# A change to a kernel

A Trainium2 kernel in raw Bass. Each change is traced through the code before it is run; then its result is given, and at the end why.

## The inputs

From the reference program:

~~~python
D_MODEL = 1024
BATCH = 1
SEQ = 512
DEPTH = 1
SSM_WIDTH = D_MODEL // 2
SSM_GROUP = 16
SSM_GROUPS = SSM_WIDTH // SSM_GROUP
SSM_STATE = 64
DT_MIN = 1e-3
DT_MAX = 1e-1
MLA_HEADS = 8
MLA_NOPE = 64
MLA_ROPE = 32
MLA_V = 64
MLA_Q_LORA = 384
MLA_KV_LORA = 256
ROPE_THETA = 10000.0
Q_BLOCK = 128
N_BRANCHES = 2
IN_SPLITS = [SSM_WIDTH,
             SSM_WIDTH + MLA_Q_LORA,
             SSM_WIDTH + MLA_Q_LORA + MLA_KV_LORA,
             SSM_WIDTH + MLA_Q_LORA + MLA_KV_LORA + MLA_ROPE]
IN_WIDTH = SSM_WIDTH + MLA_Q_LORA + MLA_KV_LORA + MLA_ROPE + N_BRANCHES * D_MODEL
MEM_TOKENS = 256
MEM_HEADS = 4
MEM_HEAD_DIM = D_MODEL // MEM_HEADS
PEER_HEADS = 8
PEER_N_KEYS = 128
PEER_EXPERTS = PEER_N_KEYS * PEER_N_KEYS
PEER_KEY_DIM = 256
PEER_HALF = PEER_KEY_DIM // 2
PEER_TOPK = 16
PEER_TOKEN_BLOCK = 128
NORM_EPS = 1e-6
kernel_name = "hybrid_s5_mla_peer_encoder"
~~~

The reference program's inputs, by name, type and shape:

~~~text
x: float32 [1, 512, 1024]
mem: float32 [1, 256, 1024]
positions: int32 [1, 512]
g_mix: float32 [1, 1024]
w_in: float32 [1, 1024, 3232]
b_gate: float32 [1, 2048]
ssm_lam_re: float32 [1, 2, 32, 64]
ssm_lam_im: float32 [1, 2, 32, 64]
ssm_log_dt: float32 [1, 2, 32]
ssm_b_re: float32 [1, 2, 32, 64, 16]
ssm_b_im: float32 [1, 2, 32, 64, 16]
ssm_c_re: float32 [1, 2, 32, 16, 64]
ssm_c_im: float32 [1, 2, 32, 16, 64]
ssm_d: float32 [1, 512]
w_ssm_glu: float32 [1, 512, 2048]
g_q_lora: float32 [1, 384]
w_uq: float32 [1, 384, 768]
g_kv_lora: float32 [1, 256]
w_ukv: float32 [1, 256, 1024]
w_mla_o: float32 [1, 512, 1024]
w_out: float32 [1, 1024, 1024]
g_mem_q: float32 [1, 1024]
g_mem_kv: float32 [1, 1024]
w_mem_q: float32 [1, 1024, 1024]
w_mem_kv: float32 [1, 1024, 2048]
w_mem_o: float32 [1, 1024, 1024]
g_peer: float32 [1, 1024]
w_peer_q: float32 [1, 1024, 2048]
peer_sub_keys: float32 [1, 8, 2, 128, 128]
peer_u: float32 [1, 16384, 1024]
peer_v: float32 [1, 16384, 1024]
g_final: float32 [1024]
~~~

## The kernel

This version passes the check below. Parts that the changes do not touch are left out, as marked.

~~~python
import math
from contextlib import ExitStack
import numpy as np
import concourse.bass as bass
import concourse.mybir as mybir
F32 = mybir.dt.float32
F32R = mybir.dt.float32r
I32 = mybir.dt.int32
U32 = mybir.dt.uint32
ALU = mybir.AluOpType
ACT = mybir.ActivationFunctionType
AX = mybir.AxisListType
P = 128
T, D = 512, 1024
NT, KD = T // P, D // P
EPS = 1e-6
SW, G, CG = 512, 32, 16
# ... lines 18 to 20 left out
GB = 8
NB = G // GB
NH, NOPE, ROPE, HV = 8, 64, 32, 64
QL, KVL = 384, 256
QD = NOPE + ROPE
MT, MH, MD = 256, 4, 256
PH, NK, KH, TOPK = 8, 128, 128, 16
NHS = 2 * PH
NG = NT * PH
VEC = {}
# ... lines 31 to 45 left out
SLOTS = 3
TOPK_STEPS = 25
SLAB = 2048
URING, VRING = 12, 12
# ... lines 50 to 64 left out
def psum_jobs():
# ... lines 66 to 98 left out
    def attend(i):
# ... lines 100 to 104 left out
        if i >= 3 and (i - 3) % NT == NT - 1:
            k += [("Om", (i - 3) // NT, d) for d in range(2)]
        return k
    for m in range(KD):
        j.append(("Qm", m))
        if m >= 2:
# ... lines 111 to 120 stand in the diff
    u = []
    for i in range(KD):
        u += [(("gs", i), [("gs", i)], False), (("gm", i), [("gm", i)], False),
              (("glu", i), [("val", i), ("gate", i)], False), (("mla", i), [("mla", i)], False)]
    u += [(("out", n), [("out", n, 0), ("out", n, 1)], True) for n in range(4)]
# ... lines 126 to 132 stand in the diff
         (("c", 0), ("cq", 1)), (("c", 1), ("ckv", 0)), (("c", 2), ("kr",)),
         (("ukv",), ("K", NH - 2))]
    for i in range(KD):
        s.append((("gates", i), ("split", "gm", i)))
        s.append((("mix", i), ("split", "mla", i)))
# ... lines 138 to 144 stand in the diff
    return w[:, lo:hi].rearrange("(k p) n -> p k n", p=P)
def encoder_layer(nc, x, mem, positions, g_mix, w_in, b_gate, ssm_lam_re, ssm_lam_im, ssm_log_dt,
                  ssm_b_re, ssm_b_im, ssm_c_re, ssm_c_im, ssm_d, w_ssm_glu, g_q_lora, w_uq,
                  g_kv_lora, w_ukv, w_mla_o, w_out, g_mem_q, g_mem_kv, w_mem_q, w_mem_kv, w_mem_o,
                  g_peer, w_peer_q, peer_sub_keys, peer_u, peer_v, g_final, consts, out):
    ctx = ExitStack()
    with ctx:
        def sb(name, *shape, dt=F32):
            return ctx.enter_context(nc.sbuf_tensor(name, list(shape), dt))
        def sem(name):
            return ctx.enter_context(nc.semaphore(name))
# ... lines 156 to 162 left out
        H = sb("H", P, NT, D)
# ... lines 164 to 167 left out
        XN, XNr = shared("XN", NT * D, "XNr")
        FTm, FTr = shared("FT", KD * T, "FTr")
        FT = FTm[:, :].rearrange("p (k t) -> p k t", k=KD)
        slabs = sb("slabs", P, SLOTS * SLAB)
        WS, WSr = shared("WS", 2 * SLAB, "WSr")
        R, Rr = shared("R", 28416, "Rr")
        xn = XN[:, :].rearrange("p (t d) -> p t d", t=NT)
        def reg(lo, *shape, base=R, parts=P):
            n = int(np.prod(shape))
            v = base[0:parts, lo:lo + n]
            names = "abcd"[:len(shape)]
            if len(shape) > 1:
                v = v.rearrange(f"p ({' '.join(names)}) -> p {' '.join(names)}",
                                **dict(zip(names, shape)))
            return v
# ... lines 183 to 225 left out
        lat = [reg(21504, T), reg(22016, T)]
        latsq = Hf[:, 0:5 * T].rearrange("p (k t) -> p k t", k=5)
        mixtmp = [[reg(16384 + 512 * (5 * q + i), T) for i in range(5)] for q in range(2)]
        mixTs = [reg(12288, KD, T, base=Rr), reg(4608, KD, T, base=Rr)]
        memx = reg(0, 2, D)
        memTs = [reg(26368, KD, MT, base=Rr), reg(22528, KD, MT, base=Rr)]
# ... lines 232 to 240 stand in the diff
        keysT = reg(20992, NHS, NK)
# ... lines 242 to 248 stand in the diff
        prod = reg(25088, D)
        sc1, cand1 = reg(26112, NK), reg(26368, TOPK * TOPK)
# ... lines 251 to 263 left out
        gate = [reg(27712 + TOPK * i, TOPK) for i in range(2)]
        wgt = [reg(27744 + TOPK * i, TOPK) for i in range(2)]
# ... lines 266 to 272 stand in the diff
        slab_in = [sem(f"slab_in{i}") for i in range(SLOTS)]
        ld_u = [sem(f"ld_u{i}") for i in range(URING)]
        ld_v = [sem(f"ld_v{i}") for i in range(VRING)]
        d_cst, d_vec, d_par, d_ssm = [sem(n) for n in ("d_cst", "d_vec", "d_par", "d_ssm")]
# ... lines 277 to 283 stand in the diff
        args_done, trig_done, table_done = [sem(n) for n in ("args_done", "trig_done", "table_done")]
        vb_done, ext_done, w_done, s_done, yg_done, pow_done = [
            sem(n) for n in ("vb_done", "ext_done", "w_done", "s_done", "yg_done", "pow_done")]
        decay_set, scanned = sem("decay_set"), sem("scanned")
        lat_sq, lat_var, lat_std, lat_done = [sem(n) for n in ("lat_sq", "lat_var", "lat_std", "lat_done")]
        rope_arg, rope_sin, kr_done, qk_done = [sem(n) for n in ("rope_arg", "rope_sin", "kr_done", "qk_done")]
        negmax, p_done = sem("negmax"), sem("p_done")
        mix_done = sem("mix_done")
        x_hi, f_hi, f_lo = sem("x_hi"), sem("f_hi"), sem("f_lo")
        w_hi, w_lo = sem("w_hi"), sem("w_lo")
        mnegmax, mp_done = sem("mnegmax"), sem("mp_done")
        qw_in, q_filled, q_copied, s_filled, s_copied = [
            sem(n) for n in ("qw_in", "q_filled", "q_copied", "s_filled", "s_copied")]
        idx_ready, gates_neg, gates_exp = [sem(n) for n in ("idx_ready", "gates_neg", "gates_exp")]
        dots, gelu_done, w_ready, diag_done, v_summed = [
            sem(n) for n in ("dots", "gelu_done", "w_ready", "diag_done", "v_summed")]
        acc_taken, final_done = sem("acc_taken"), sem("final_done")
        xg_done = sem("xg_done")
# ... lines 302 to 312 left out
        def await_full(eng, key):
            b, n = place[key]
            eng.wait_ge(filled[b], n + 1)
            return ps[b]
        def empty(key):
            return drained[place[key][0]]
        def await_drained(eng, key):
            b, n = place[key]
            eng.wait_ge(drained[b], n + 1)
        plan = slab_plan()
        slab_no = {k: i for i, (k, _) in enumerate(plan)}
        def slab(key, *shape):
            s = (slab_no[key] % SLOTS) * SLAB
            n = int(np.prod(shape))
            return slabs[:, s:s + n].rearrange("p (k n) -> p k n", k=shape[0])
        def slab_parts(key):
# ... lines 329 to 331 left out
            if kind == "c" and key[1] < 2:
                lo = SW + 256 * key[1]
                return [(slab(key, 8, 256), rows(w_in, lo, lo + 256))]
            if kind == "c":
                lo = SW + 512
# ... lines 337 to 339 left out
                for i in range(2):
                    at = 128 + 64 * i
# ... lines 342 to 350 left out
            if kind == "mix":
                lo = P * key[1]
# ... lines 353 to 356 left out
            if kind == "gates":
                lo = SW + QL + KVL + ROPE + 128 * key[1]
# ... lines 359 to 361 left out
            w, lo = {"out": (w_out, 0), "mk": (w_mem_kv, 0), "mv": (w_mem_kv, D), "mq": (w_mem_q, 0),
# ... lines 363 to 369 left out
        def await_slab(pe, key):
            n = slab_no[key]
            pe.wait_ge(slab_in[n % SLOTS], slab_need[n])
        units = split_units()
        unit_no = {k: i for i, (k, _, _) in enumerate(units)}
        def unit(key):
# ... lines 376 to 386 left out
            no = unit_no[key]
            if whole:
                base, at, step = (FTr, WSr)[no % 2], 0, SLAB
            else:
                base, at, step = WSr, SLAB * (no % 2), SLAB // 2
            return src, [base[:, at + step * q:at + step * q + n].rearrange("p (k n) -> p k n", k=src.shape[1])
                         for q in range(2)]
        def unit_slab(key):
            kind, i = key
            return {"glu": ("mix", i), "mla": ("mix", i), "gs": ("gates", i), "gm": ("gates", i),
                    "mq": ("mq", i // 2)}.get(kind, key)
        def await_place(eng, no):
            key, _, whole = units[no]
            if no == 0:
                return
            if key == ("out", 0):
                await_full(eng, ("gm", KD - 1))
            elif whole != units[no - 1][2] or key == ("out", 1):
                await_full(eng, units[no - 1 - (key == ("out", 1))][1][-1])
# ... lines 406 to 414 stand in the diff
        def _(sp):
            sp.dma_start(cst[:, :], consts).then_inc(d_cst, 16)
            for i, w in enumerate((ssm_lam_re, ssm_lam_im)):
                sp.dma_start(parrow[i].rearrange("g (d p) -> g d p", d=2),
                             w[0].rearrange("d g p -> g d p")).then_inc(d_par, 16)
            sp.dma_start(dtrow, ssm_log_dt[0].rearrange("d g -> g d"), allow_slow_non_contiguous=True).then_inc(d_par, 16)
            sp.dma_start(drow[:, 0:CG], ssm_d[0].rearrange("(g c) -> g c", g=G)).then_inc(d_par, 16)
            for t in range(NT):
                sp.dma_start(xn[:, t, :], x[0, P * t:P * t + P, :]).then_inc(d_x[t], 16)
            for name, w in (("g_mix", g_mix), ("g_mem_q", g_mem_q), ("g_mem_kv", g_mem_kv),
                            ("g_peer", g_peer), ("b_gate", b_gate), ("g_q_lora", g_q_lora),
                            ("g_kv_lora", g_kv_lora)):
                lo, n = VEC[name]
                sp.dma_start(vecrow[lo:lo + n, :], w[0].rearrange("(k p) -> k p", p=P)).then_inc(d_vec, 16)
            def load_slab(n):
                key = plan[n][0]
                if n >= SLOTS:
                    last = plan[n - SLOTS][1]
                    if last[0] == "split":
                        sp.wait_ge(w_lo, unit_no[last[1:]] + 1)
                    else:
                        await_full(sp, last)
                for dst, src in slab_parts(key):
                    sp.dma_start(dst, src).then_inc(slab_in[n % SLOTS], 16)
# ... lines 439 to 442 left out
            for q in range(NB):
                await_drained(sp, ("D", q, NB - 1))
                if q:
                    await_full(sp, ("Y", q - 1))
# ... lines 447 to 452 left out
            await_full(sp, ("Y", NB - 1))
            for k in range(3):
                src = w_uq[P * k:P * k + P, :].rearrange("p (h n) -> p h n", h=NH)
                sp.dma_start(wuq[:, k, :, 0:QD], src).then_inc(d_wuq, 16)
                sp.dma_start(wuq[:, k, :, QD:QD + 16], src[:, :, NOPE + 16:QD]).then_inc(d_wuq, 16)
                sp.dma_start(wuq[:, k, :, QD + 16:P], src[:, :, NOPE:NOPE + 16]).then_inc(d_wuq, 16)
            sp.dma_start(posb, positions[0].partition_broadcast(P)).then_inc(d_pos, 16)
            sp.dma_start(H[:, :, :], x[0].rearrange("(t p) d -> p t d", p=P)).then_inc(d_res, 16)
            for n in range(6, len(plan)):
                if plan[n][0] == ("mk", 0):
                    sp.wait_ge(mix_done, KD)
                    sp.dma_start(memx, mem[0].rearrange("(t p) d -> p t d", p=P)).then_inc(d_mem, 16)
                    sp.dma_start(keyraw, peer_sub_keys[0].rearrange("h s n d -> n (h s) d")).then_inc(d_key, 16)
                if plan[n][0] == ("mo", 1):
# ... lines 467 to 482 stand in the diff
            for t in range(NT):
                sp.wait_ge(final_done, t + 1)
                sp.dma_start(out[0, P * t:P * t + P, :], xn[:, t, :]).then_inc(d_out, 16)
            sp.wait_ge(d_out, 16 * NT)
        NORMS = (NT, 2, NT, NT, NT)
        before = [sum(NORMS[:k]) for k in range(6)]
        PARTS = [(0, (0, 1, 2, 3)), (1, (0, 1)), (2, (0, 1)), (2, (2, 3)), (3, (0,)), (3, (1,)), (3, (2, 3))]
# ... lines 490 to 492 left out
        def _(act):
# ... lines 494 to 498 left out
            def copy_out(key, dst, src, scale=1.0):
                act.activation(dst, src, ACT.Copy, scale=scale).then_inc(empty(key), 1)
            def squares(part, src, scratch, kind=None):
                k, tiles = PARTS[part]
# ... lines 503 to 511 left out
                lo, hi = 16 * k + tiles[0], 16 * k + tiles[-1] + 1
                act.activation(stat[:, 8 + lo:8 + hi], stat[:, 4 + lo:4 + hi], ACT.Sqrt).then_inc(std_done, 1)
            def high(key, dst, src, scale=1.0):
                act.activation(dst, src, ACT.Copy, scale=scale).then_inc(x_hi, 1)
            def split(no):
                if no >= len(units):
                    return
                src, (hi, lo) = unit(units[no][0])
                await_slab(act, unit_slab(units[no][0]))
                await_place(act, no)
                act.activation(hi, src, ACT.Copy).then_inc(w_hi, 1)
# ... lines 523 to 680 left out
            for i in range(KD):
# ... lines 682 to 684 left out
                for n, kind in enumerate(("gs", "gm")):
                    b = await_full(act, (kind, i))
                    c = VEC["b_gate"][0] + KD * n + i
                    act.activation(s[1 + n], b[:, :], ACT.Sigmoid,
                                   bias=vec[:, c:c + 1]).then_inc(empty((kind, i)), 1)
                    split(4 * i + 2 + n)
                b = await_full(act, ("gate", i))
                act.activation(s[0], b[:, :], ACT.Sigmoid).then_inc(empty(("gate", i)), 1)
# ... lines 693 to 706 left out
            split(unit_no[("mq", 0)])
            split(unit_no[("mq", 1)])
            for q in range(4):
                b = await_full(act, ("keyT", q))
                copy_out(("keyT", q), keysT[:, 4 * q:4 * q + 4, :].rearrange("p k n -> p (k n)"), b[:, :])
            features("g_mem_q", "hT", hTs[0], T, parts=True)
# ... lines 713 to 726 stand in the diff
                b = await_full(act, ("Qm", m))
                copy_out(("Qm", m), QmT[:, m, :], b[:, :])
                if m + 2 < KD:
                    split(unit_no[("mq", m + 2)])
                if m >= 2:
                    attend(2 * m - 4)
# ... lines 733 to 740 stand in the diff
                    c = VEC["g_peer"][0] + n
                    ins = act.activation(FT[:, n, P * t:P * t + P], b[:, P * n:P * n + P], ACT.Copy, scale=vec[:, c:c + 1])
                ins.then_inc(empty(("p0", t, 0)), 1)
# ... lines 744 to 758 stand in the diff
                    copy_out(("pT", k), FT[:, k, 2 * P:T], b[:, 2 * P:T], scale=vec[:, c:c + 1])
            def queries_out(h, s, first=False):
                act.wait_ge(q_filled, h * 2 + (s + 1))
                if not first:
                    act.wait_ge(s_filled, h * 2 + (s - 1))
                cols = slice(2 * P if first else 0, T)
                act.activation(qhs[s][:, cols], ps[4 + s][:, cols], ACT.Copy).then_inc(q_copied, 1)
            def gate_exponentials(g):
                act.wait_ge(gates_neg, g + 1)
                act.activation(ex, cv, ACT.Exp, bias=nmx, accum_out=esum).then_inc(gates_exp, 1)
            def gelu_of(g):
                act.wait_ge(dots, (g + 1) * TOPK)
                act.activation(gel, act_row, ACT.Gelu_apprx_tanh).then_inc(gelu_done, 1)
            def diagonals(g, t, first=False, slots=range(TOPK)):
                act.wait_ge(w_ready, g + 1)
                for s in slots:
                    if not first:
                        act.wait_ge(v_summed, g * TOPK + (s - DRING + 1))
# ... lines 777 to 783 stand in the diff
                    if not last or t < 2:
                        gate_exponentials(g + 2)
                    if last and t == NT - 1:
                        diagonals(g, t)
# ... lines 788 to 805 stand in the diff
            head(PH - 1, last=True)
            final_root(2)
            final_root(3)
        @block.vector
        def _(dve):
# ... lines 811 to 821 left out
            def low(key, dst, src, hi, scale=None):
                highs[0] += 1
                dve.wait_ge(x_hi, highs[0])
                if scale is None:
                    ins = dve.tensor_tensor(dst, src, hi, ALU.subtract)
                else:
                    ins = dve.scalar_tensor_tensor(dst, src, scale, hi, ALU.mult, ALU.subtract)
                ins.then_inc(empty(key), 1)
# ... lines 830 to 834 left out
            def split(no):
                if no >= len(units):
                    return
                src, (hi, lo) = unit(units[no][0])
                await_slab(dve, unit_slab(units[no][0]))
                await_place(dve, no)
                dve.wait_ge(w_hi, no + 1)
                dve.tensor_tensor(lo, src, hi, ALU.subtract).then_inc(w_lo, 1)
            def normalise(part, src, dst):
                k, tiles = PARTS[part]
                lo, hi = 16 * k + tiles[0], 16 * k + tiles[-1] + 1
# ... lines 846 to 903 left out
            for r in range(2):
                px, py = 34 + 8 * r, 50 + 8 * r
                base = 16 + 9 * r
# ... lines 907 to 957 left out
            def scaled_latents(k):
                first, n, src, name = ((0, 2, ckvT, "g_kv_lora"), (2, 3, cqT, "g_q_lora"))[k]
# ... lines 960 to 1111 left out
            for n in range(4):
                b = await_full(dve, ("Km", n))
                dve.tensor_copy(KmT[:, 2 * n:2 * n + 2, :].rearrange("p m t -> p (m t)"), b[:, :]).then_inc(empty(("Km", n)), 1)
                split(unit_no[("mk", 0)] + n + 2)
            for n in range(4):
                b = await_full(dve, ("Vm", n))
                dve.tensor_copy(Vm[:, :, 256 * n:256 * n + 256],
                                b[:, :].rearrange("p (t n) -> p t n", t=2)).then_inc(empty(("Vm", n)), 1)
                split(unit_no[("mv", 0)] + n + 2)
            low_features("g_mem_q", "hT", hTs, T)
            def attend(i):
# ... lines 1123 to 1126 left out
                if 2 <= i < MH * NT + 2:
                    h, qt = divmod(i - 2, NT)
                    b = await_full(dve, ("PTm", i - 2))
                    if h >= 2:
# ... lines 1131 to 1141 stand in the diff
                if m >= 2:
                    attend(2 * m - 4)
# ... lines 1144 to 1162 stand in the diff
                    c = VEC["g_peer"][0] + 4 + n
                    ins = dve.tensor_scalar(FT[:, 4 + n, P * t:P * t + P], b[:, P * n:P * n + P], vec[:, c:c + 1], None, ALU.mult)
# ... lines 1165 to 1178 stand in the diff
                ins.then_inc(c_loop, 1)
                dve.wait_ge(c_loop, count[0])
# ... lines 1181 to 1186 left out
            def scores(h, first=False):
                for s in range(2):
                    dve.wait_ge(s_filled, h * 2 + (s + 1))
                    t0 = 2 if first else 0
                    lstep(dve.tensor_copy(SC[:, t0:, s, :],
                                          ps[6 + s][:, P * t0:].rearrange("p (t n) -> p t n", n=NK)))
                dve.sem_inc(s_copied, 1)
            def topk(t):
# ... lines 1195 to 1212 left out
                dve.sem_inc(idx_ready, 1)
            def gates_of(g, t):
                dve.wait_ge(gates_exp, g + 1)
                lstep(dve.reciprocal(rinv, esum))
                lstep(dve.tensor_scalar(gate[t % 2], ex, rinv, None, ALU.mult))
            def dot_products(g, t, slots=range(TOPK)):
                for s in slots:
                    i = g * TOPK + s
                    dve.wait_ge(ld_u[i % URING], (i // URING + 1) * 16)
                    dve.tensor_tensor_reduce(prod, Ub[i % URING], xn[:, t, :], 1.0, 0.0, ALU.mult, ALU.add,
                                             act_row[:, s:s + 1]).then_inc(dots, 1)
                    dve.wait_ge(dots, g * TOPK + (s + 1))
            def weights(g, t):
                dve.wait_ge(gelu_done, g + 1)
                lstep(dve.tensor_tensor(wgt[t % 2], gel, gate[t % 2], ALU.mult))
                dve.sem_inc(w_ready, 1)
            def take_sum(g, t):
                dve.wait_ge(v_summed, (g + 1) * TOPK)
                for n in range(2):
                    h = H[:, t, 512 * n:512 * n + 512]
# ... lines 1233 to 1247 stand in the diff
                    if ahead:
                        gates_of(g + 2, t)
            def final_variance(t):
                step(dve.tensor_tensor_reduce(prod, H[:, t, :], H[:, t, :], 1.0, 0.0, ALU.mult, ALU.add, sumsq(4, t)))
                dve.tensor_scalar(stat[:, 68 + t:69 + t], sumsq(4, t), 1.0 / D, EPS, ALU.mult, ALU.add).then_inc(var_done, 1)
            def final_rows(t):
# ... lines 1254 to 1256 left out
                dve.scalar_tensor_tensor(xn[:, t, :], H[:, t, :], c, gfrow, ALU.mult, ALU.mult).then_inc(final_done, 1)
            def early_scores(t):
                b = await_full(dve, ("s0", t))
                lstep(dve.tensor_copy(SC[:, t, :, :], b[:, 0:2 * NK].rearrange("p (s n) -> p s n", s=2)))
# ... lines 1261 to 1289 stand in the diff
            head(PH - 1, last=True)
            for t in range(NT - 1):
# ... lines 1292 to 1300 left out
        def _(pe):
            def turn(key, pieces):
                b = take(pe, key)
                for dst, src in pieces(b):
                    n = src.shape[0]
                    last = pe.transpose(dst, src, ident[0:n, 0:n])
                last.then_inc(full(key), 1)
            def product(key, groups, ready=None):
                b = take(pe, key)
                for m, (dst, terms) in enumerate(groups(b)):
                    for n, (lhs, rhs) in enumerate(terms):
                        if ready and m == 0 and n * KD % len(terms) == 0:
                            ready(n * KD // len(terms))
                        last = pe.matmul(dst, lhs, rhs, start=(n == 0), stop=(n == len(terms) - 1))
                last.then_inc(full(key), 1)
            def columns(t):
                return slice(P * t, P * t + P)
            def three(lhs, rhs):
                def terms(ks, by_tile=False):
                    pairs = ((0, 0), (1, 0), (0, 1))
                    order = [(k, q) for k in range(ks) for q in pairs] if by_tile else [(k, q) for q in pairs for k in range(ks)]
                    return [(lhs(a, k), rhs(b, k)) for k, (a, b) in order]
                return terms
# ... lines 1324 to 1463 left out
            for n in range(4):
                pe.wait_ge(w_lo, unit_no[("out", n)] + 1)
                w = unit(("out", n))[1]
                for p in range(2):
                    first = (n, p) == (0, 0)
# ... lines 1469 to 1501 left out
            def attend(i):
                h, qt = divmod(i, NT)
                if i < MH * NT:
                    if qt == 0:
                        await_drained(pe, ("Qm", 2 * h))
                        await_drained(pe, ("Qm", 2 * h + 1))
# ... lines 1508 to 1522 left out
            for m in range(KD):
                memory_query(m)
                if m >= 2:
                    attend(2 * m - 4)
# ... lines 1527 to 1543 stand in the diff
                    turn(("p0", t, half), lambda b: [(b[:, columns(n)], xn[:, t, columns(4 * half + n)]) for n in range(4)])
            def early_query(t):
                product(("q0", t), lambda b: [
                    (b[:, columns(s)], [(qw[:, k, columns(s)], FT[:, k, columns(t)]) for k in range(KD)])
                    for s in range(2)], lambda k: await_drained(pe, ("p0", t, k // 4)))
# ... lines 1549 to 1568 stand in the diff
            for k in range(KD):
                await_drained(pe, ("pT", k))
            def queries(h, s, first=False):
                if s == 0 and not first:
                    pe.wait_ge(qw_in, h * 16)
                cols = slice(2 * P if first else 0, T)
                for k in range(KD):
                    ins = pe.matmul(ps[4 + s][:, cols], qw[:, k, columns(s)], FT[:, k, cols],
                                    start=(k == 0), stop=(k == KD - 1))
                ins.then_inc(q_filled, 1)
            def scores(h, s, first=False):
                pe.wait_ge(q_copied, h * 2 + (s + 1))
                if not first:
                    pe.wait_ge(s_copied, h)
                for t in range(2 if first else 0, NT):
# ... lines 1584 to 1590 stand in the diff
                    i = g * TOPK + s
                    pe.wait_ge(ld_v[i % VRING], (i // VRING + 1) * 16)
                    pe.wait_ge(diag_done, g * TOPK + (s + 1))
                    for n in range(2):
# ... lines 1595 to 1608 stand in the diff
            queries(0, 1, first=True)
            scores(0, 0, first=True)
            scores(0, 1, first=True)
            head(0, first=True)
# ... lines 1613 to 1616 left out
        def _(pool):
# ... lines 1618 to 1670 left out
            def output_matrices(q):
                for half in range(2):
                    lo = GB * q + NB * half
# ... lines 1674 to 1688 left out
            output_matrices(0)
            table_level(5)
# ... lines 1691 to 1704 stand in the diff
            def u_row(g, t, s):
                i = g * TOPK + s
                if i >= URING:
                    pool.wait_ge(dots, i - (URING - 1))
                gather(Ub[i % URING], peer_u, idx[t], s, ld_u[i % URING])
            def v_row(g, t, s):
                i = g * TOPK + s
                if i >= VRING:
# ... lines 1713 to 1719 stand in the diff
                        pool.wait_ge(idx_ready, g + 2)
# ... lines 1721 to 1734 stand in the diff
                head(h)
            head(PH - 1, last=True)
# ... lines 1737 to 1756 left out
~~~

## The check

Each version is built for the chip and then run in the instruction-level simulator with its race detector on. The run must end, and the outputs must be finite and agree with the reference within bounds. A version can fail by a data race, a semaphore race, a deadlock, NaN or inf, wrong values, a read of memory that it has not written, or a refusal by the build. The simulator fills memory that was never written with NaN and refuses most reads of bytes that still belong to an earlier tile.

## Change 1, to the kernel above

~~~diff
--- before.py
+++ after.py
@@ -111,10 +111,11 @@
             j += attend(2 * m - 4) + attend(2 * m - 3)
     for i in range(2 * KD - 4, MH * NT + 3):
         j += attend(i)
-    j += [("mo", n) for n in range(4)]
-    j += [("late", 0, 2), ("p0", 0, 0), ("p0", 0, 1), ("late", 0, 3), ("q0", 0), ("s0", 0)]
-    j += [("p0", 1, 0), ("p0", 1, 1), ("late", 1, 2), ("q0", 1), ("s0", 1)]
-    j += [("late", 1, 3)] + [("late", n, t) for n in (2, 3) for t in (2, 3)]
+    j += [("mo", 0, n) for n in range(4)]
+    j += [("mo", 1, 0), ("p0", 0, 0), ("p0", 0, 1), ("mo", 1, 1), ("q0", 0), ("s0", 0)]
+    j += [("mo", 1, 2), ("mo", 1, 3), ("mo", 2, 0), ("mo", 3, 0)]
+    j += [("p0", 1, 0), ("p0", 1, 1), ("mo", 2, 1), ("q0", 1), ("s0", 1)]
+    j += [("mo", 3, 1)] + [("mo", t, n) for n in (2, 3) for t in (2, 3)]
     j += [("pT", k) for k in range(KD)]
     return j
 def split_units():
@@ -126,7 +127,6 @@
     u += [(("mk", n), [("Km", n)], True) for n in range(4)]
     u += [(("mv", n), [("Vm", n)], True) for n in range(4)]
     u += [(("mq", m), [("Qm", m)], False) for m in range(KD)]
-    u += [(("mo", n), [("mo", n)], True) for n in range(4)]
     return u
 def slab_plan():
     s = [(("u", 0), ("u", 3)), (("u", 1), ("u", 3)),
@@ -138,7 +138,7 @@
     for kind in ("out", "mk", "mv"):
         s += [((kind, n), ("split", kind, n)) for n in range(4)]
     s += [(("mq", n), ("split", "mq", 2 * n + 1)) for n in range(4)]
-    s += [(("mo", n), ("split", "mo", n)) for n in range(4)]
+    s += [(("mo", n), ("mo", 3, n)) for n in range(2)]
     s.append((("pq", 0), ("pT", KD - 1)))
     return s
 def rows(w, lo, hi):
@@ -232,9 +232,9 @@
         KmT, Vm = reg(2048, KD, MT), reg(9728, 2, D)
         hTs = [FTs[1], reg(4608, KD, T, base=Rr)]
         QmT = reg(12288, KD, T)
-        OmTs = [reg(24320, KD, 2 * P, base=Rr), reg(26368, KD, 2 * P, base=Rr)]
-        OmF = [reg(8704, 4, 2 * P), reg(19456, 4, 2 * P)]
-        late_w = [XN[:, 2048:4096].rearrange("p (k n) -> p k n", k=KD), reg(4608, KD, 256), reg(6656, KD, 256)]
+        OmT01 = reg(24064, 2, KD, P)
+        OmT = [OmT01[:, 0], OmT01[:, 1], reg(8704, KD, P), reg(19456, KD, P)]
+        mo_late = [XN[:, 2048:4096].rearrange("p (k n) -> p k n", k=KD), reg(4608, KD, 256)]
         Pmm = [reg(16384, MT), reg(16640, MT)]
         PTm = [reg(16896, 2, T), reg(17920, 2, T)]
         keyraw = reg(18944, NHS, KH)
@@ -242,7 +242,7 @@
         qhs = [reg(0, T), reg(512, T)]
         qh2 = reg(0, 2, T)
         SC = reg(1024, NT, 2, NK)
-        Vb = [reg(3072 + D * i, D) for i in range(VRING)]
+        Vb = [reg(at, D) for at in (10240, 11264, 12288, 13312, 14336, 3072, 7168, 4096, 5120, 6144, 8192, 9216)]
         diag = [reg((19456 if i < 8 else 1024) + P * i, P) for i in range(DRING)]
         gprow = reg(23040, D)
         gfrow = reg(24064, D)
@@ -266,7 +266,7 @@
         act_row = reg(27776, TOPK)
         gel = reg(27792, TOPK)
         junk = reg(17408, D)
-        junk2 = reg(19456, D)
+        junk1, junk2 = reg(24064, D), reg(19456, D)
         ps = [ctx.enter_context(nc.psum_tensor(f"bank{i}", [P, 512], F32)) for i in range(8)]
         filled = [sem(f"filled{i}") for i in range(8)]
         drained = [sem(f"drained{i}") for i in range(8)]
@@ -277,7 +277,7 @@
         d_x = [sem(f"d_x{t}") for t in range(NT)]
         d_res, d_wuq, d_pos, d_mem, d_key = [sem(n) for n in ("d_res", "d_wuq", "d_pos", "d_mem", "d_key")]
         d_grow, d_frow, d_out, d_within = sem("d_grow"), sem("d_frow"), sem("d_out"), sem("d_within")
-        d_late = [sem(f"d_late{i}") for i in range(3)]
+        d_late = [sem(f"d_late{i}") for i in range(2)]
         c_dve, c_act, c_pool, c_loop = [sem(n) for n in ("c_dve", "c_act", "c_pool", "c_loop")]
         sq_done, var_done, std_done, xn_done = [sem(n) for n in ("sq_done", "var_done", "std_done", "xn_done")]
         ones_set, zeros_set, par_rows = [sem(n) for n in ("ones_set", "zeros_set", "par_rows")]
@@ -406,9 +406,10 @@
             elif no >= 2:
                 await_full(eng, units[no - 2][1][-1])
         qw = slab(("pq", 0), 8, 256)
-        Ub = [slabs[:, D * i:D * i + D] for i in range(2 * SLOTS)
-              if i // 2 != slab_no[("pq", 0)] % SLOTS] + [WS[:, D * i:D * i + D] for i in range(4)] + \
-            [reg(3072 + D * i, D) for i in range(VRING, 16)]
+        Ub = [WS[:, D * i:D * i + D] for i in range(4)] + [reg(15360 + D * i, D) for i in range(4)]
+        for n in range(2):
+            at = SLAB * (slab_no[("mo", n)] % SLOTS)
+            Ub += [slabs[:, at + D * i:at + D * i + D] for i in range(2)]
         assert len(Ub) == URING
         block = ctx.enter_context(nc.Block())
         @block.sync
@@ -467,16 +468,13 @@
                     await_full(sp, ("Vm", 3))
                     sp.dma_start(gprow, g_peer[0].partition_broadcast(P)).then_inc(d_grow, 16)
                     await_full(sp, ("hT", KD - 1))
-                    sp.dma_start(late_w[0], rows(w_mem_o, 0, 256)).then_inc(d_late[0], 16)
+                    sp.dma_start(mo_late[0], rows(w_mem_o, 512, 768)).then_inc(d_late[0], 16)
                 load_slab(n)
-                if plan[n][0] == ("mo", 3):
-                    await_full(sp, ("Qm", KD - 1))
-                    for i in range(1, 3):
-                        sp.dma_start(late_w[i], rows(w_mem_o, 256 * i, 256 * i + 256)).then_inc(d_late[i], 16)
-            await_full(sp, ("mo", 3))
+            await_full(sp, ("Qm", KD - 1))
+            sp.dma_start(mo_late[1], rows(w_mem_o, 768, 1024)).then_inc(d_late[1], 16)
+            await_full(sp, ("mo", 1, 3))
+            sp.wait_ge(sq_done, 6)
             sp.dma_start(gfrow, g_final.partition_broadcast(P)).then_inc(d_frow, 16)
-            await_full(sp, ("late", 0, 3))
-            sp.dma_start(late_w[0], rows(w_mem_o, 768, 1024)).then_inc(d_late[0], 16)
             for h in range(1, PH):
                 sp.wait_ge(q_filled, h * 2)
                 sp.dma_start(qw, rows(w_peer_q, h * 256, h * 256 + 256)).then_inc(qw_in, 16)
@@ -713,14 +711,14 @@
             def attend(i):
                 if i < MH * NT:
                     exponentials(i, "Sm", MT, Pmm, mnegmax, MD ** -0.5, 92, "PTm")
-                if i in (12, 15):
-                    split(unit_no[("mo", i // 15)])
                 if i >= 3 and (i - 3) % NT == NT - 1:
                     h = (i - 3) // NT
                     for d in range(2):
                         b = await_full(act, ("Om", h, d))
-                        act.activation(OmF[h // 2][:, 2 * (h % 2) + d, :], b[:, 256:512], ACT.Copy)
-                        high(("Om", h, d), OmTs[0][:, 2 * h + d, :], b[:, 0:256])
+                        act.activation(OmT01[:, :, 2 * h + d, :],
+                                       b[:, 0:2 * P].rearrange("p (t n) -> p t n", t=2), ACT.Copy)
+                        act.activation(OmT[2][:, 2 * h + d, :], b[:, 2 * P:3 * P], ACT.Copy)
+                        copy_out(("Om", h, d), OmT[3][:, 2 * h + d, :], b[:, 3 * P:T])
             for q in range(4):
                 await_full(act, ("keyT", q))
             for m in range(KD):
@@ -733,8 +731,6 @@
                     attend(2 * m - 3)
             for i in range(2 * KD - 4, MH * NT + 3):
                 attend(i)
-            split(unit_no[("mo", 2)])
-            split(unit_no[("mo", 3)])
             def early_features(t):
                 b = await_full(act, ("p0", t, 0))
                 for n in range(4):
@@ -744,15 +740,7 @@
             def early_query(t):
                 b = await_full(act, ("q0", t))
                 copy_out(("q0", t), qh2[:, :, P * t:P * t + P], b[:, 0:2 * P].rearrange("p (s n) -> p s n", s=2))
-            squares(4, H, junk, lambda n, t: ("mo", n))
-            squares(5, H, junk, lambda n, t: ("mo", n))
-            early_features(0)
-            early_query(0)
-            early_features(1)
-            early_query(1)
             def later_features():
-                await_full(act, ("late", 3, 3))
-                squares(6, H, junk2, lambda n, t: ("late", n, t))
                 for k in range(KD):
                     b = await_full(act, ("pT", k))
                     c = VEC["g_peer"][0] + k
@@ -777,7 +765,7 @@
                     act.activation(diag[s % DRING], ident, ACT.Copy,
                                    scale=wgt[t % 2][:, s:s + 1]).then_inc(diag_done, 1)
             def head(h, first=False, last=False):
-                for t in range(NT):
+                for t in range(1 if first else 0, NT):
                     g = h * NT + t
                     if t < 2 and not last:
                         queries_out(h + 1, t)
@@ -788,18 +776,31 @@
                         final_root(0)
                         final_root(1)
                     else:
-                        diagonals(g, t, first and t == 0)
+                        diagonals(g, t)
                     if not last or t < NT - 1:
                         gelu_of(g + 1)
             def final_root(t):
                 act.wait_ge(var_done, len(PARTS) + t + 1)
                 act.activation(stat[:, 72 + t:73 + t], stat[:, 68 + t:69 + t], ACT.Sqrt).then_inc(std_done, 1)
+            squares(4, H, junk1, lambda n, t: ("mo", t, n))
+            early_features(0)
+            early_query(0)
             gate_exponentials(0)
+            squares(5, H, junk1, lambda n, t: ("mo", t, n))
+            early_features(1)
+            early_query(1)
             gate_exponentials(1)
+            await_full(act, ("mo", 3, 3))
+            squares(6, H, junk2, lambda n, t: ("mo", t, n))
+            gelu_of(0)
             later_features()
+            diagonals(0, 0, True, range(8))
             queries_out(0, 0, True)
             queries_out(0, 1, True)
-            gelu_of(0)
+            diagonals(0, 0, True, range(8, TOPK))
+            gate_exponentials(2)
+            queries_out(1, 0)
+            gelu_of(1)
             head(0, first=True)
             for h in range(1, PH - 1):
                 head(h)
@@ -1131,11 +1132,6 @@
                         await_full(dve, ("Om", h - 2, 1))
                     dve.tensor_copy(PTm[h % 2][:, :, P * qt:P * qt + P],
                                     b[:, 0:MT].rearrange("p (k q) -> p k q", k=2)).then_inc(empty(("PTm", i - 2)), 1)
-                if i >= 3 and (i - 3) % NT == NT - 1:
-                    h = (i - 3) // NT
-                    for d in range(2):
-                        b = await_full(dve, ("Om", h, d))
-                        low(("Om", h, d), OmTs[1][:, 2 * h + d, :], b[:, 0:256], OmTs[0][:, 2 * h + d, :])
             for m in range(KD):
                 if m + 2 < KD:
                     split(unit_no[("mq", m + 2)])
@@ -1144,19 +1140,19 @@
                     attend(2 * m - 3)
             for i in range(2 * KD - 4, MH * NT + 3):
                 attend(i)
-            for n in range(4):
-                b = await_full(dve, ("mo", n))
-                h = H[:, 0:2, 256 * n:256 * n + 256]
-                dve.tensor_tensor(h, b[:, :].rearrange("p (t n) -> p t n", t=2), h,
-                                  ALU.add).then_inc(empty(("mo", n)), 1)
-                if n < 2:
-                    if n == 0:
-                        dve.wait_ge(w_lo, unit_no[("mo", 2)])
-                    split(unit_no[("mo", 2)] + n)
-            for n in range(4):
-                await_drained(dve, ("mo", n))
-            normalise(4, H, xn)
-            normalise(5, H, xn)
+            def mem_out(*pieces):
+                for t, n in pieces:
+                    b = await_full(dve, ("mo", t, n))
+                    h = H[:, t, 256 * n:256 * n + 256]
+                    dve.tensor_tensor(h, b[:, 0:256], h, ALU.add).then_inc(empty(("mo", t, n)), 1)
+            def normal_tiles(part, *tiles):
+                for t in tiles:
+                    for n in range(4):
+                        await_drained(dve, ("mo", t, n))
+                normalise(part, H, xn)
+            mem_out((0, 0), (0, 1), (0, 2), (0, 3))
+            normal_tiles(4, 0)
+            mem_out((1, 0))
             def early_features(t):
                 b = await_full(dve, ("p0", t, 1))
                 for n in range(4):
@@ -1165,14 +1161,10 @@
                 ins.then_inc(empty(("p0", t, 1)), 1)
             def gained(t):
                 dve.tensor_tensor(xn[:, t, :], xn[:, t, :], gprow, ALU.mult).then_inc(xg_done, 1)
-            def later(*pieces):
-                for n, t in pieces:
-                    b = await_full(dve, ("late", n, t))
-                    h = H[:, t, 256 * n:256 * n + 256]
-                    dve.tensor_tensor(h, b[:, 0:256], h, ALU.add).then_inc(empty(("late", n, t)), 1)
             early_features(0)
             dve.wait_ge(d_grow, 16)
             gained(0)
+            mem_out((1, 1))
             count = [0]
             def lstep(ins):
                 count[0] += 1
@@ -1233,15 +1225,14 @@
                     lstep(dve.tensor_tensor(h, ps[2 * (t % 2) + n][:, :], h, ALU.add))
                 dve.sem_inc(acc_taken, 1)
             def head(h, first=False, last=False):
-                for t in range(NT):
+                for t in range(1 if first else 0, NT):
                     g = h * NT + t
                     ahead = not last or t < 2
                     if t == 2 and not last:
                         scores(h + 1)
                     if ahead:
                         topk((t + 2) % NT)
-                    if not first or t:
-                        take_sum(g + (-1), (t - 1) % NT)
+                    take_sum(g + (-1), (t - 1) % NT)
                     if not last or t < NT - 1:
                         dot_products(g + 1, (t + 1) % NT)
                         weights(g + 1, (t + 1) % NT)
@@ -1261,29 +1252,35 @@
                 dve.sem_inc(empty(("s0", t)), 1)
             early_scores(0)
             topk(0)
+            mem_out((1, 2), (1, 3))
+            normal_tiles(5, 1)
+            dve.wait_ge(xg_done, 1)
+            dot_products(0, 0, range(1))
             early_features(1)
             gained(1)
-            later((0, 2), (0, 3), (1, 2))
+            dot_products(0, 0, range(1, 6))
+            mem_out((2, 0), (3, 0), (2, 1))
             gates_of(0, 0)
             early_scores(1)
-            later((1, 3))
             topk(1)
-            later((2, 2), (2, 3))
+            mem_out((3, 1), (2, 2))
+            dot_products(0, 0, range(6, 13))
+            mem_out((3, 2), (2, 3), (3, 3))
+            dot_products(0, 0, range(13, TOPK))
+            normal_tiles(6, 2, 3)
+            weights(0, 0)
             gates_of(1, 1)
-            dve.wait_ge(xg_done, 1)
-            dot_products(0, 0, range(URING))
-            later((3, 2), (3, 3))
-            for n in range(4):
-                for t in (2, 3):
-                    await_drained(dve, ("late", n, t))
-            normalise(6, H, xn)
-            dot_products(0, 0, range(URING, TOPK))
+            dve.wait_ge(xg_done, 2)
+            dot_products(1, 1, range(8))
             await_full(dve, ("pT", KD - 1))
             gained(2)
             gained(3)
             scores(0, first=True)
+            topk(2)
             dve.wait_ge(xg_done, NT)
-            weights(0, 0)
+            dot_products(1, 1, range(8, TOPK))
+            weights(1, 1)
+            gates_of(2, 0)
             head(0, first=True)
             for h in range(1, PH - 1):
                 head(h)
@@ -1527,17 +1524,14 @@
                     attend(2 * m - 3)
             for i in range(2 * KD - 4, MH * NT + 3):
                 attend(i)
-            for n in range(4):
-                pe.wait_ge(w_lo, unit_no[("mo", n)] + 1)
-                w = unit(("mo", n))[1]
-                product(("mo", n), lambda b: [
-                    (b[:, 256 * t:256 * t + 256],
-                     three(lambda a, k: OmTs[a][:, k, columns(t)], lambda a, k: w[a][:, k, :])(KD, n == 0))
-                    for t in range(2)], None if n else lambda k: await_drained(pe, ("Om", k // 2, k % 2)))
-            def late(n, t):
-                pe.wait_ge(d_late[n % 3], 16 * (n // 3 + 1))
-                product(("late", n, t), lambda b: [
-                    (b[:, 0:256], [(OmF[k // 4][:, k % 4, columns(t - 2)], late_w[n % 3][:, k, :]) for k in range(KD)])])
+            def mem_out(t, n):
+                if n < 2:
+                    await_slab(pe, ("mo", n))
+                else:
+                    pe.wait_ge(d_late[n - 2], 16)
+                w = slab(("mo", n), 8, 256) if n < 2 else mo_late[n - 2]
+                product(("mo", t, n), lambda b: [(b[:, 0:256], [(OmT[t][:, k, :], w[:, k, :]) for k in range(KD)])],
+                        (lambda k: await_drained(pe, ("Om", k // 2, k % 2))) if (t, n) == (0, 0) else None)
             def early_turns(t):
                 pe.wait_ge(xn_done, before[3] + 1 + t)
                 for half in range(2):
@@ -1549,20 +1543,26 @@
                 await_drained(pe, ("q0", t))
                 product(("s0", t), lambda b: [
                     (b[:, columns(s)], [(qhs[s][:, columns(t)], keysT[:, s, :])]) for s in range(2)])
+            for n in range(4):
+                mem_out(0, n)
+            mem_out(1, 0)
+            early_turns(0)
+            mem_out(1, 1)
             for q in range(4):
                 await_drained(pe, ("keyT", q))
             await_slab(pe, ("pq", 0))
-            late(0, 2)
-            early_turns(0)
-            late(0, 3)
             early_query(0)
+            mem_out(1, 2)
+            mem_out(1, 3)
+            mem_out(2, 0)
+            mem_out(3, 0)
             early_turns(1)
-            late(1, 2)
+            mem_out(2, 1)
             early_query(1)
-            late(1, 3)
+            mem_out(3, 1)
             for n in (2, 3):
                 for t in (2, 3):
-                    late(n, t)
+                    mem_out(t, n)
             pe.wait_ge(xn_done, before[4])
             for k in range(KD):
                 turn(("pT", k), lambda b: [(b[:, columns(t)], xn[:, t, columns(k)]) for t in (2, 3)])
@@ -1584,7 +1584,7 @@
                     keys = keysT[:, h * 2 + s, :]
                     ins = pe.matmul(ps[6 + s][:, columns(t)], qhs[s][:, columns(t)], keys, start=True, stop=True)
                 ins.then_inc(s_filled, 1)
-            def group(g, t, taken=True, then=None):
+            def group(g, t, taken=True, between=None):
                 if taken:
                     pe.wait_ge(acc_taken, g - 1)
                 for s in range(TOPK):
@@ -1595,14 +1595,22 @@
                         last = pe.matmul(ps[2 * (t % 2) + n][:, :], diag[s % DRING], Vb[i % VRING][:, 512 * n:512 * n + 512],
                                          start=(s == 0), stop=(s == TOPK - 1))
                     last.then_inc(v_summed, 1)
-                    if then and s == TOPK // 2:
-                        scores(*then)
+                    if between and s in between:
+                        between[s]()
             def head(h, first=False, last=False):
                 for t in range(NT):
-                    then = (h + 1, t) if t < 2 and not last else None
-                    if then:
+                    more = t < 2 and not last
+                    if first and t == 0:
+                        between = {7: lambda: queries(h + 1, 0)}
+                    elif first and t == 1:
+                        queries(h + 1, 1)
+                        between = {3: lambda: scores(h + 1, 0), TOPK // 2: lambda: scores(h + 1, 1)}
+                    elif more:
                         queries(h + 1, t)
-                    group(h * NT + t, t, taken=not first or t >= 2, then=then)
+                        between = {TOPK // 2: lambda: scores(h + 1, t)}
+                    else:
+                        between = None
+                    group(h * NT + t, t, taken=not first or t >= 2, between=between)
             for b in range(8):
                 pe.wait_ge(drained[b], uses[b])
             queries(0, 0, first=True)
@@ -1691,14 +1699,6 @@
             pool.sem_inc(table_done, 1)
             for q in range(1, NB):
                 output_matrices(q)
-            for no in (unit_no[("mo", 0)], unit_no[("mo", 1)]):
-                src, (hi, lo) = unit(units[no][0])
-                await_slab(pool, unit_slab(units[no][0]))
-                await_place(pool, no)
-                await_full(pool, ("Qm", KD - 1))
-                pool.wait_ge(w_lo, no)
-                pool.wait_ge(w_hi, no + 1)
-                pool.tensor_tensor(lo, src, hi, ALU.subtract).then_inc(w_lo, 1)
             def gather(dst, table, ix, s, signal):
                 pool.indirect_dma_start(out=dst, out_offset=None, in_=table,
                                         in_offset=bass.IndirectOffsetOnAxis(ap=ix[:, s:s + 1], axis=0)).then_inc(signal, 16)
@@ -1713,7 +1713,7 @@
                     pool.wait_ge(v_summed, i - (VRING - 1))
                 gather(Vb[i % VRING], peer_v, idx[t], s, ld_v[i % VRING])
             def head(h, first=False, last=False):
-                for t in range(NT):
+                for t in range(1 if first else 0, NT):
                     g = h * NT + t
                     more = not last or t < NT - 1
                     if more:
@@ -1721,14 +1721,22 @@
                     for s in range(TOPK):
                         if more:
                             u_row(g + 1, (t + 1) % NT, s)
-                        if not first or t or s >= VRING:
-                            v_row(g, t, s)
-            await_full(pool, ("mo", 3))
+                        v_row(g, t, s)
             pool.wait_ge(idx_ready, 1)
             for s in range(TOPK):
+                if s in (8, 10):
+                    await_full(pool, ("mo", 3, (s - 8) // 2))
                 u_row(0, 0, s)
-            await_full(pool, ("late", 3, 3))
-            for s in range(VRING):
+            for s in range(4):
+                v_row(0, 0, s)
+            pool.wait_ge(idx_ready, 2)
+            for s in range(TOPK):
+                u_row(1, 1, s)
+                if s + 4 == 7:
+                    await_full(pool, ("mo", 3, 3))
+                if s + 4 < VRING:
+                    v_row(0, 0, s + 4)
+            for s in range(VRING, TOPK):
                 v_row(0, 0, s)
             head(0, first=True)
             for h in range(1, PH - 1):
~~~

### Trace

1. Hunks in order.
- psum_jobs: `late` jobs go; `("mo", t, n)` becomes one job per token tile and 256-column piece.
- split_units and slab_plan: the four `mo` units go; slabs `("mo",0)` and `("mo",1)` live until `("mo",3,n)`.
- Buffers: `OmT01` at R 24064..26112, `OmT[2]` 8704..9728, `OmT[3]` 19456..20480; `mo_late` in XN 2048..4096 and R 4608..6656; `Vb` reordered; `junk1` at 24064; `d_late` has two semaphores; `Ub` is WS, R 15360..19456 and the two mo slabs.
- SP: new late loads; `gfrow` waits on `("mo",1,3)` and `sq_done` 6.
- ACT: three Om copies, no splits, reordered prologue, part of head 0 pulled forward.
- DVE: `mem_out`, dot products pulled forward, head 0 starts at t=1.
- PE: `mem_out`, new order, `between` callbacks.
- Pool: splits removed, gathers pulled forward.

2. Does PE issue order match the job list? Numbering from 0: (0,0..3)=0..3, (1,0)=4, p0=5,6, (1,1)=7, q0=8, s0=9, (1,2)=10, (1,3)=11, (2,0)=12, (3,0)=13, p1=14,15, (2,1)=16, q1=17, s1=18, (3,1)=19, (2,2),(3,2),(2,3),(3,3)=20..23, pT=24..31. The PE calls run in exactly this order. Bank assignment is left out; a rotation over eight is used below.

3. Can the eight-bank rotation deadlock? Job 12 needs 4 drained, and DVE drains (1,0) before `early_features(0)`. Job 14 needs 6, job 15 needs 7: both drained before topk(0). `normal_tiles(5, 1)` needs 10 and 11, which need only 2 and 3. DVE next waits for job 15 with 12 and 13 still full; 14 and 15 use other banks, so PE gets there. Jobs 20 and 21 need 12 and 13, drained by `mem_out((2, 0), (3, 0), (2, 1))`. Jobs 22 and 23 need p1, drained by ACT and DVE. No cycle.

4. ACT against DVE. `gate_exponentials(0)` precedes `squares(5...)` on ACT, and DVE runs topk(0) before `normal_tiles(5, 1)`, so neither blocks. `gates_of(0, 0)` precedes topk(1), so `cv`, `ex` and `esum` are read before group 1 rewrites them; `gates_of(1, 1)` likewise precedes topk(2). `act_row` is rewritten by `dot_products(1, 1, range(8))` only after `weights(0, 0)` waits for `gelu_done` 1.

5. Are Om bytes ready and free? Feature index 2h+d is k, and PE awaits `("Om", k // 2, k % 2)` for all eight k inside (0,0). The three activations increment drained on the last only; ScalarE is strict FIFO, which the Trainium skill's PSUM page states, so the last one's completion covers the earlier two. `OmT[3]` lies in keyraw, but ACT awaits all `keyT` first. `OmT01` overlaps `memTs[1]` at 24064..24576; PE read that for Km and Vm before any Om. Removing `high` and `low` takes x_hi increments and waits out together.

6. Do later tenants hit live OmT bytes? `junk1` (24064..25088) is OmT[0]: `squares(4` runs after the mo(0,n) pieces, and PE issues (0,3) last of them; its exact wait is in left-out lines. `prod` (25088..26112) is OmT[1]: the first dot product follows DVE's `await_full` of (1,3). `junk2` and diag slots 0..7 take OmT[3] after `await_full(act, ("mo", 3, 3))`. topk's visible scratch begins at 26112, where OmT01 ends.

7. Is `gfrow` safe over `junk1`? It waits for (1,3) and `sq_done` 6. If squares increments once per part, parts 0..5 give six, so the fifth-indexed square is complete. The increment sits in left-out lines; `act.wait_ge(var_done, len(PARTS) + t + 1)` shows that the sister count goes by part, which agrees. Nothing printed contradicts it.

8. Gathers. WS's last unit readers are Qm products, before s0, hence before idx_ready 1. Ub[4..7] cover QmT, Pmm, PTm and keyraw up to 19456, all dead by then. Ub[8,9] wait at s=8 for (3,0), the last use of slab mo 0; Ub[10,11] wait at s=10 for (3,1), the last use of slab mo 1. DVE drains what these need before slot 6. i=12 needs dots 1, already done; i=15 needs dots 4.
Vb rows 0..6 sit at 10240..15360, 3072 and 7168..8192: Vm, QmT, KmT and hTs are dead. Rows 7..11 (4096..7168 and 8192..10240) hit mo_late[1] and OmT[2]; the wait for (3,3) stands at `s + 4 == 7`, before row 7.

9. mo_late. The first waits for hT KD-1, so the xn tiles are transposed; tiles 2 and 3 are next rewritten by `normal_tiles(6, 2, 3)`, after (3,2) and (3,3) are drained. The second waits for Qm KD-1, the last reader of hTs[1]. Slabs mo0, mo1 and pq0 are consecutive in the plan, hence in distinct slots, and their predecessors end at mq splits that still happen.

10. Group 1 pulled forward. u16..u31 wait for dots 5..20; DVE reaches 24 before needing u24. Rows v12..15 wait for v_summed 1..4, and come after u31 in the Pool queue. DVE's `weights(1, 1)` needs gelu_of(1), behind `queries_out(1, 0)`, needing q_filled 3. PE issues that after s=7 of group 0, which needs diagonals 1..8, v0..7 and qw_in 16. SP loads qw at q_filled 2. ACT issues `diagonals(0, 0, True, range(8))`, both first queries_out, then the rest and gate_exponentials(2), which needs only topk(2). topk(2) needs `scores(0)`, which PE has finished before group 0. The chain ends.

11. Head 0. t=1 on PE: `queries(1, 1)`, then scores(1,0) after s=3 needs q_copied 3 and s_copied 1; scores(1,1) after s=8 needs q_copied 4. ACT's t=1 copies (1,1) first, before its diagonals. Bank 4 was released by q_copied 1, bank 5 by 2. DVE's t=2 waits for s_filled 4. `take_sum(0)` at t=1 gives acc_taken 1 before group 2 asks for it. idx_ready is 3 when Pool asks for g+2 = 3; idx counts continue in step. A middle head uses `TOPK // 2` with t bound at call time, as the callback runs inside that trip; the last head has `between = None`.

12. Operand legality: OmT and weights are both F32, shapes [128,128] and [128,256], output 256 columns in one bank. Gathers write SBUF only. The xn dot products wait xg_done 1, 2 and NT.

13. Every new alias and reordered wait closes in the printed lines, apart from the left-out `sq_done` count, the wait inside squares and the bank placement. The riskiest access is the Vb row 7 gather over mo_late[1], closed by `await_full(pool, ("mo", 3, 3))`; next is gfrow over junk1, closed by `sp.wait_ge(sq_done, 6)` if counted per part. The forecast is that the version passes, with a data race as the residual risk.

Verdict before the run: it passes the check (chance of passing: 82 in 100).

### Result

The version passed the check. It also gave the right result on a Trainium2 chip.

## Why change 1 passed

A near version failed with a data race:

~~~text
RaceCondition: Single-core race (core 0)
WRITE(R) without proper synchronization with prior op READ(R) which is PE instruction #2791, but this WRITE is only synchronized with PE instructions through #2790.
Prior Instruction I-11340 :  PE Matmult wait:S[drained3]>=40 out=[dt.float32@bank3_set:[[512, 128], [1, 256]]] in=[dt.float32@R_set+4608:[[28416, 128], [1, 256]], dt.float32@R_set+19456:[[28416, 128], [1, 128]]] start_tensor_calc=True stop_tensor_calc=False tile_size=(128, 128) tile_position=(0, 0) 
[cut]
~~~

From that version to this one:

~~~diff
--- before.py
+++ after.py
@@ -791,4 +791,5 @@
             early_query(1)
             gate_exponentials(1)
+            await_full(act, ("mo", 3, 3))
             squares(6, H, junk2, lambda n, t: ("mo", t, n))
             gelu_of(0)
~~~

The easiest break is R 19456..20480, shared by `OmT[3]`, `reg(19456, KD, P)`, and `junk2 = reg(19456, D)`. `squares(6, H, junk2, ...)` handles tiles 2 and 3 and is handed keys `("mo", t, n)`. PE issues (2,2), (3,2), (2,3), (3,3), so tile 2's last product comes before (3,3), which still reads `OmT[3]`.

`await_full(act, ("mo", 3, 3))`, the only line by which this version differs, closes that. The near run shows what it prevents. The prior read takes `R_set+4608`, which is `mo_late[1]`, and `R_set+19456`, the first k slice of `OmT[3]`, with `start_tensor_calc=True`: the first matmul of (3,3), PE #2791. The write was ordered only through #2790, which fits the last matmul of (2,3).

The printed part of the message does not name the writer; it is likely the square of tile 2 into `junk2`. The deciding rule, that a write must be ordered after every earlier read of those bytes, comes from the message; the overlap comes from the code. How `squares` waits is left out. The later `diag` slots 0..7 reuse the same bytes behind the same line. Pool's row 7 over `mo_late[1]` has its own wait on (3,3).

The trace in hindsight. The forecast was right. Step 6 decided it: "`junk2` and diag slots 0..7 take OmT[3] after" the (3,3) wait. Step 13 ranked the Vb row 7 gather riskiest and did not name this access, though step 6 had closed it.

Recounted: `u16..u31` wait for dots 5..20, (3,3) is job 23, and rows 7..11 cover the ranges given.

Step 3 assumed an eight-bank rotation and step 7 a per-part `sq_done`; both rest on left-out lines, as does the wait inside `squares` in step 6. Step 5 infers completion order from the strict FIFO that the Trainium skill's PSUM page states for ScalarE. The pass settles these doubts for the simulator, and a right result on the chip is reported.

To carry over. When scratch is laid over an operand that several products read, find the last product to read it in PE issue order and check that the writer waits for that one, not only for the products whose results it consumes.
